# A change to a kernel

A Trainium2 kernel in Tile for eight cores. Each change is traced through the code before it is run; then its result is given, and at the end why.

## The inputs

From the reference program:

~~~python
D_MODEL = 1024
BATCH = 1
SEQ = 256
DEPTH = 1
MIX_WIDTH = D_MODEL
HEAD_DIM = 64
RWKV_WIDTH = MIX_WIDTH // 2
RWKV_HEADS = RWKV_WIDTH // HEAD_DIM
MOBA_WIDTH = MIX_WIDTH - RWKV_WIDTH
MOBA_HEADS = MOBA_WIDTH // HEAD_DIM
DECAY_LORA = 64
ICLR_LORA = 64
GATE_LORA = 128
DECAY_SCALE = math.exp(-0.5)
GN_EPS = 64e-5
MOBA_BLOCK = 256
MOBA_TOPK = 3
MOBA_Q_CHUNK = 32
MEM_LEN = 256
XATTN_HEADS = 4
XATTN_HEAD_DIM = D_MODEL // XATTN_HEADS
D_FF = 4 * D_MODEL
NORM_EPS = 1e-6
RWKV_IN = 3 * RWKV_WIDTH + DECAY_LORA + ICLR_LORA + GATE_LORA
MOBA_IN = 3 * MOBA_WIDTH
IN_WIDTH = RWKV_IN + MOBA_IN
kernel_name = "hymba_rwkv7_moba_xattn_sqrelu"
_drawn_inputs = setup_float32
def setup_float32(seed: int = 0) -> dict:
    key = jax.random.key(0)
    ks = jax.random.split(key, 26)
    L = DEPTH
    f32 = jnp.float32
    nrm = lambda k, shape, s: jax.random.normal(k, shape, f32) * s
    return {
        "x": nrm(ks[0], (BATCH, SEQ, D_MODEL), 1.0),
        "mem": nrm(ks[1], (BATCH, MEM_LEN, D_MODEL), 1.0),
        "norm_mix": 1.0 + nrm(ks[2], (L, D_MODEL), 0.02),
        "w_in": nrm(ks[3], (L, D_MODEL, IN_WIDTH), D_MODEL ** -0.5),
        "rwkv_mu": jax.random.uniform(ks[4], (L, RWKV_IN), f32),
        "rwkv_w0": jax.random.uniform(ks[5], (L, RWKV_WIDTH), f32, -3.0, 1.0),
        "rwkv_w_up": nrm(ks[6], (L, DECAY_LORA, RWKV_WIDTH), 0.1 * DECAY_LORA ** -0.5),
        "rwkv_a0": nrm(ks[7], (L, RWKV_WIDTH), 0.1),
        "rwkv_a_up": nrm(ks[8], (L, ICLR_LORA, RWKV_WIDTH), 0.1 * ICLR_LORA ** -0.5),
        "rwkv_g_up": nrm(ks[9], (L, GATE_LORA, RWKV_WIDTH), GATE_LORA ** -0.5),
        "rwkv_k_k": 0.85 + nrm(ks[10], (L, RWKV_WIDTH), 0.02),
        "rwkv_k_a": 1.0 + nrm(ks[11], (L, RWKV_WIDTH), 0.02),
        "rwkv_r_k": nrm(ks[12], (L, RWKV_HEADS, HEAD_DIM), 0.1),
        "rwkv_ln_w": 1.0 + nrm(ks[13], (L, RWKV_WIDTH), 0.02),
        "rwkv_ln_b": nrm(ks[14], (L, RWKV_WIDTH), 0.01),
        "w_mix_out": nrm(ks[15], (L, MIX_WIDTH, D_MODEL), MIX_WIDTH ** -0.5),
        "norm_xattn": 1.0 + nrm(ks[16], (L, D_MODEL), 0.02),
        "norm_mem": 1.0 + nrm(ks[17], (L, D_MODEL), 0.02),
        "w_xq": nrm(ks[18], (L, D_MODEL, D_MODEL), D_MODEL ** -0.5),
        "w_xkv": nrm(ks[19], (L, D_MODEL, 2 * D_MODEL), D_MODEL ** -0.5),
        "w_xo": nrm(ks[20], (L, D_MODEL, D_MODEL), D_MODEL ** -0.5),
        "norm_ffn": 1.0 + nrm(ks[21], (L, D_MODEL), 0.02),
        "w_ff1": nrm(ks[22], (L, D_MODEL, D_FF), D_MODEL ** -0.5),
        "w_ff2": nrm(ks[23], (L, D_FF, D_MODEL), D_FF ** -0.5),
        "norm_final": 1.0 + nrm(ks[24], (D_MODEL,), 0.02),
    }
def setup_float32(seed=0):
    import zlib
    import numpy as np
    out = dict(_drawn_inputs(seed))
    spreads = {}
    factors = {'norm_mix': 3.729,
     'rwkv_w_up': 8.0,
     'rwkv_a0': 3.055,
     'rwkv_a_up': 3.557,
     'rwkv_k_k': 200.0,
     'rwkv_k_a': 6.699,
     'rwkv_ln_w': 49.143,
     'rwkv_ln_b': 172.425,
     'norm_xattn': 8.0,
     'norm_mem': 8.0,
     'norm_ffn': 16.98,
     'norm_final': 23.547}
    for name, (base, spread) in spreads.items():
        noise = np.random.default_rng([zlib.crc32(name.encode()), seed]).standard_normal(out[name].shape)
        drawn = base * np.exp(spread * noise) if base else spread * noise
        out[name] = __import__('jax').numpy.asarray(drawn.astype(out[name].dtype))
    for name, factor in factors.items():
        out[name] = (out[name] * factor).astype(out[name].dtype)
    return out
def setup_inputs():
    return {k: jnp.asarray(v).astype(jnp.bfloat16) for k, v in setup_float32(0).items()}
~~~

## The kernel

This version passes the check below. Parts that the changes do not touch are left out, as marked.

~~~python
import math
import numpy as np
import ml_dtypes
from concourse import mybir, bass
BF = mybir.dt.bfloat16
F32 = mybir.dt.float32
ACT = mybir.ActivationFunctionType
ALU = mybir.AluOpType
AX = mybir.AxisListType
GROUPS = [list(range(8))]
EPS = 1e-6
GN_EPS = 64e-5
SDEC = 0.5 * math.exp(-0.5)
def input_shard_spec():
    a = ("core_a", "core_b", "hbm")
    return {
        "rwkv_w0": (None, a),
        "rwkv_w_up": (None, None, a),
        "rwkv_a0": (None, a),
        "rwkv_a_up": (None, None, a),
        "rwkv_g_up": (None, None, a),
        "rwkv_k_k": (None, a),
# ... lines 23 to 36 left out
    def blk(n):
        return (i[:, None] // n == i[None, :] // n).astype(np.float32)
    def lev(l):
        return up * (blk(2 ** l) - blk(2 ** (l - 1)))
# ... lines 41 to 51 left out
def kernel(tc, ins, outs):
# ... lines 53 to 59 left out
    with tc.sbuf_pool(name="sb", bufs=1) as sb, tc.psum_pool(name="psp", bufs=6) as pp, \
            tc.psum_pool(name="psq", bufs=2) as pq_:
        def S(shape, dt, name):
            return sb.tile(shape, dt, name=name)
        def PS(name, dt=F32):
            return pp.tile([128, 512 if dt == F32 else 1024], dt, name=name, tag="ps")
        def PX(name, dt=F32):
            return pq_.tile([128, 512 if dt == F32 else 1024], dt, name=name, tag="px")
        mm = nc.tensor.matmul
        TT = nc.vector.tensor_tensor
        TS = nc.vector.tensor_scalar
        STT = nc.vector.scalar_tensor_tensor
        act = nc.scalar.activation
        w_in = ins["w_in"]
        mu = ins["rwkv_mu"]
        hd = pid // 2
        xt = S([128, 2, 1024], BF, "xt")
        ident = S([128, 128], BF, "ident")
# ... lines 78 to 80 left out
        prow2 = S([4, 128], BF, "prow2")
        wl = S([128, 8, 256], BF, "wl")
        wh = {}
        def load_head(nm, base):
            wh[nm] = S([128, 8, 64], BF, "w_" + nm)
            nc.sync.dma_start(
                out=wh[nm][:],
                in_=w_in[0, :, bass.ds(pid * 64 + base, 64)].rearrange("(k p) n -> p k n", p=128))
# ... lines 89 to 104 left out
        gup = S([128, 64], BF, "gup")
        nmem = S([8, 128], BF, "nmem")
# ... lines 107 to 113 left out
        nc.vector.memset(nhalf[:], -0.5)
        uT = S([128, 8, 257], BF, "uT")
        nc.vector.memset(uT[:, :, 0:1], 0.0)
        ones = S([128, 128], F32, "ones")
        nc.vector.memset(ones[:], 1.0)
        cs = S([128, 129], F32, "cs")
        nc.vector.memset(cs[:, 0:1], 0.0)
        rsf = S([128, 257], F32, "rsf")
        nc.vector.memset(rsf[:, 0:1], 0.0)
        rscp = S([128, 129], F32, "rscp")
        nc.vector.memset(rscp[0:64, 0:1], 0.0)
        def pool_loads():
            nc.gpsimd.dma_start(out=gup[:], in_=ins["rwkv_g_up"][0])
            nc.gpsimd.dma_start(out=prow2[3:4, :], in_=mu[0:1, 1664:1792])
            nc.gpsimd.dma_start(out=prow2[0:1, 0:64], in_=ins["rwkv_r_k"][0])
            for i, n in enumerate(("rwkv_ln_w", "rwkv_ln_b")):
                nc.gpsimd.dma_start(out=prow2[1 + i:2 + i, 0:64], in_=ins[n][0:1, :])
            nc.gpsimd.dma_start(out=nmem[:], in_=ins["norm_mem"][0].rearrange("(k p) -> k p", p=128))
        late = S([128, 12, 128], BF, "late")
        lsrc = c_late[:, :].rearrange("p (a b) -> p a b", b=128)
        nc.sync.dma_start(out=late[:, 0:6, :], in_=lsrc[:, 0:6, :])
        load_head("v", 1024)
        cf = S([128, 400], F32, "cf")
        nc.sync.dma_start(out=cf[:], in_=c_f[:, :])
        nc.sync.dma_start(out=late[:, 6:12, :], in_=lsrc[:, 6:12, :])
        gmat, caus, cbd = cf[:, 0:128], cf[:, 128:256], cf[:, 256:384]
        sel = cf[:, 384:400].rearrange("p (a r) -> p a r", r=8)
        obd, m_z1, m_lo, m_rb = late[:, 0, :], late[:, 1, :], late[:, 2, :], late[:, 3, :]
        m_k = late[:, 4:6, :]
        wmqk = S([128, 8, 2, 64], BF, "wmqk")
        wmv = S([128, 8, 64], BF, "wmv")
# ... lines 145 to 164 left out
        def load_gain(n):
            g = S([128, 256], BF, "g_" + n)
            src = ins[n][0] if n != "norm_final" else ins[n]
            for j in range(4):
                nc.sync.dma_start(
                    out=g[32 * j:32 * j + 32, :], in_=src[256 * j:256 * j + 256].unsqueeze(0).broadcast_to([32, 256]))
            gains[n] = g
# ... lines 172 to 175 left out
        def load_kv(i, w):
            return nc.sync.dma_start(
                out=w[:],
                in_=ins["w_xkv"][0, :, bass.ds(hd * 256 + 1024 * i, 256)].rearrange("(k p) n -> p k n", p=128))
        def load_xo(d):
            return nc.sync.dma_start(
                out=wxo[:, d],
                in_=ins["w_xo"][0, 128 * d:128 * d + 128, :].rearrange("p (j b c) -> p j (b c)", j=4, b=2)[
                    :, :, bass.ds((pid % 2) * 128, 128)])
# ... lines 185 to 187 left out
        def after(d, inst):
            tc.add_manual_dep(
                d.ins, inst.ins.name,
                mybir.DependencyInfo(mybir.DependencyClass.Sync, mybir.DependencyReason.DATA), reason="dma order")
        def col(t, i):
            return t[:, i:i + 1]
        ET = mybir.EngineType
        sched = tc.manual_schedule(engines={ET.PE, ET.DVE, ET.Activation, ET.Pool})
        sched.__enter__()
        pw = PX("pwarm")
        def heat(n):
            for _ in range(n):
                mm(pw[:, 0:256], lhsT=warm[:, 0:128], rhs=warm[:], start=True, stop=True)
        def powm(x, name, n):
            r = S([128, n], F32, name)
            nc.gpsimd.tensor_tensor(out=r[:], in0=x, in1=nhalf[:, 0:n], op=ALU.pow)
            return r
        heat(16)
        psn = PS("psn", BF)
        nc.tensor.transpose(psn[:, 0:8], nmix[:], ident[0:8, 0:8])
        gT = S([128, 8], F32, "gT")
        nc.vector.tensor_copy(out=gT[:], in_=psn[:, 0:8])
# ... lines 210 to 215 left out
        def x_rs(b):
            TS(out=msx[:, b:b + 1], in0=ssx[:, b:b + 1], scalar1=1.0 / 1024, scalar2=EPS, op0=ALU.mult, op1=ALU.add)
            nc.gpsimd.tensor_tensor(out=rsx[:, b:b + 1], in0=msx[:, b:b + 1], in1=nhalf[:, 0:1], op=ALU.pow)
# ... lines 219 to 235 left out
        heat(6)
        def zcp(w, name):
            ps = PS("z_" + name)
            for k in range(8):
                for c in range(2):
                    mm(ps[64 * c:64 * c + 64, 0:129], lhsT=w[:, k, :], rhs=uT[:, k, 128 * c:128 * c + 129],
                       start=(k == 0), stop=(k == 7))
            return ps
        def mix_a(ps, n, rst, name):
            zs = S([128, n + 1], F32, "zs_" + name)
            TT(out=zs[:], in0=ps[:, 0:n + 1], in1=rst[:, 0:n + 1], op=ALU.mult)
            return zs
        def mix_b(zs, i, n, dt, name):
            t = S([128, n], F32, "mt_" + name)
            m = S([128, n], dt, "m_" + name)
            act(out=t[:], in_=zs[:, 1:n + 1], func=ACT.Copy, scale=col(OM, i))
            return t, m
        def mix_c(zs, tm, i, n):
            t, m = tm
            STT(out=m[:], in0=zs[:, 0:n], scalar=col(P, i), in1=t[:], op0=ALU.mult, op1=ALU.add)
            return m
# ... lines 257 to 263 left out
        P = S([128, 13], F32, "P")
        OM = S([128, 13], F32, "OM")
        HP = S([128, 13], F32, "HP")
# ... lines 267 to 287 left out
        def spread2_a(src, name, a, b, op0, op1):
            p2 = PX(name + "_p2")
            mm(p2[:, 0:2], lhsT=src, rhs=obd[:, 0:128:64], start=True, stop=True)
            x = S([128, 2], F32, name + "_x")
            TS(out=x[:], in0=p2[:, 0:2], scalar1=a, scalar2=b, op0=op0, op1=op1)
            return powm(x[:], name + "_r", 2)
        def spread2_b(r, name):
            pb = PS(name + "_pb")
            for c in range(2):
                mm(pb[64 * c:64 * c + 64, 0:128], lhsT=r[:, c:c + 1].broadcast_to([128, 64]), rhs=identf[:],
                   start=True, stop=True)
            return pb
        rkk = spread2_a(sq[:], "kk", 1e-24, 1.0, ALU.max, ALU.mult)
        pool_loads()
        twd = S([128, 128], BF, "twd")
        act(out=twd[:], in_=mwd[:], func=ACT.Tanh)
        mad = mix_c(zs_ad, mtad, 4, 128)
        psw = PS("psw")
        mm(psw[:, 0:128], lhsT=wupbd[:], rhs=twd[:], start=True, stop=True)
        psa = PX("psa")
        mm(psa[:, 0:128], lhsT=aupbd[:], rhs=mad[:], start=True, stop=True)
        th = S([128, 128], F32, "th")
        act(out=th[:], in_=psw[:, 0:128], func=ACT.Tanh, scale=0.5, bias=col(HP, 5))
        zs_r = mix_a(pz_r, 128, rscp, "r")
        ta = S([128, 128], F32, "ta")
        act(out=ta[:], in_=psa[:, 0:128], func=ACT.Tanh, scale=0.5, bias=col(HP, 6))
        inv = spread2_b(rkk, "kk")
        nc.vector.tensor_tensor_scan(
            out=cs[:, 1:129], data0=ones[:], data1=th[:], initial=0.0, op0=ALU.add, op1=ALU.add)
        cb = S([128, 2], F32, "cb")
        TS(out=cb[:, 0:1], in0=cs[:, 64:65], scalar1=SDEC, scalar2=None, op0=ALU.mult)
        TS(out=cb[:, 1:2], in0=cs[:, 64:65], scalar1=-SDEC, scalar2=None, op0=ALU.mult)
        EW = S([128, 129], F32, "EW")
        EWi = S([128, 128], F32, "EWi")
        emid = S([128, 1], F32, "emid")
        act(out=EW[:], in_=cs[:], func=ACT.Exp, scale=-SDEC, bias=cb[:, 0:1])
        act(out=EWi[:], in_=cs[:, 1:129], func=ACT.Exp, scale=SDEC, bias=cb[:, 1:2])
        mtr = mix_b(zs_r, 0, 128, F32, "r")
        act(out=emid[:], in_=cs[:, 64:65], func=ACT.Exp, scale=-SDEC)
        kkn = S([128, 128], F32, "kkn")
        STT(out=kkn[:], in0=mk[:], scalar=col(P, 7), in1=inv[:, 0:128], op0=ALU.mult, op1=ALU.mult)
        b2 = S([128, 128], F32, "b2")
        STT(out=b2[:], in0=ta[:], scalar=1.0, in1=kkn[:], op0=ALU.add, op1=ALU.mult)
        ar = S([128, 2, 128], BF, "ar")
        STT(out=ar[:, 0, :], in0=kkn[:], scalar=-1.0, in1=EW[:, 0:128], op0=ALU.mult, op1=ALU.mult)
        be = S([128, 128], BF, "be")
        TT(out=be[:], in0=b2[:], in1=EWi[:], op=ALU.mult)
        ka = S([128, 128], F32, "ka")
        nc.gpsimd.tensor_scalar(out=ka[:], in0=ta[:], scalar1=col(HP, 8), scalar2=C0[:], op0=ALU.mult, op1=ALU.add)
        kp = S([128, 128], F32, "kp")
        nc.gpsimd.tensor_tensor(out=kp[:], in0=mk[:], in1=ka[:], op=ALU.mult)
        kap = S([128, 128], BF, "kap")
        nc.gpsimd.tensor_tensor(out=kap[:], in0=kp[:], in1=EWi[:], op=ALU.mult)
        pz_v = zcp(wh["v"], "v")
        zs_v = mix_a(pz_v, 128, rscp, "v")
        mtv = mix_b(zs_v, 2, 128, F32, "v")
        mr = mix_c(zs_r, mtr, 0, 128)
        TT(out=ar[:, 1, :], in0=mr[:], in1=EW[:, 1:129], op=ALU.mult)
        mv = mix_c(zs_v, mtv, 2, 128)
        Z1, M, RB, RA = [None] * 2, [None] * 2, [None] * 2, [None] * 2
        pas, pks, AKRK = [], [], []
        for c in range(2):
            s = slice(64 * c, 64 * c + 64)
            pa = PS(f"pa{c}")
            mm(pa[:, 128:256], lhsT=be[s, :], rhs=ar[s, 0, :], start=True, stop=True)
            mm(pa[:, 0:128], lhsT=ar[s, 0, :], rhs=be[s, :], start=True, stop=True)
            pas.append(pa)
        psv = PX("psv")
        for c in range(2):
            z = S([128, 128], BF, f"z1_{c}")
# ... lines 358 to 379 left out
        side = []
        def add(fn):
            side.append(fn)
        def run(n=1):
            for _ in range(n):
                if side:
                    side.pop(0)()
        G = {}
        @add
        def _():
            nc.gpsimd.tensor_copy(out=prow2[0:3, 64:128], in_=prow2[0:3, 0:64])
            psp2 = PX("pspar2", BF)
            nc.tensor.transpose(psp2[:, 0:4], prow2[:], ident[0:4, 0:4])
            nc.vector.tensor_copy(out=P[:, 9:13], in_=psp2[:, 0:4])
            nc.gpsimd.tensor_scalar(
                out=OM[:, 12:13], in0=P[:, 12:13], scalar1=-1.0, scalar2=1.0, op0=ALU.mult, op1=ALU.add)
            G["gd"] = PX("psgd")
            for k in range(8):
                mm(G["gd"][:, 0:257], lhsT=wl[:, k, 128:256], rhs=uT[:, k, :], start=(k == 0), stop=(k == 7))
        @add
        def _():
            G["bon"] = S([128, 128], BF, "bon")
            nc.gpsimd.tensor_scalar(out=kp[:], in0=kp[:], scalar1=col(P, 9), scalar2=None, op0=ALU.mult)
            nc.gpsimd.tensor_tensor(out=G["bon"][:], in0=mr[:], in1=kp[:], op=ALU.mult)
            zs = mix_a(G["gd"], 256, rsf, "gd")
            tm = mix_b(zs, 12, 256, F32, "gd")
            G["z"] = (zs, tm)
        @add
        def _():
            G["pqk"] = PX("pqk")
            for k in range(8):
                mm(G["pqk"][:, 0:256], lhsT=wmqk[:, k, :, :], rhs=uT[:, k, 1:257], start=(k == 0), stop=(k == 7))
            mgd = mix_c(*G["z"], 12, 256)
            tg = S([128, 256], F32, "tg")
            act(out=tg[:], in_=mgd[:], func=ACT.Tanh, scale=0.5)
            G["sg"] = S([128, 256], BF, "sg")
            nc.gpsimd.tensor_scalar(out=G["sg"][:], in0=tg[:], scalar1=0.5, scalar2=0.5, op0=ALU.mult, op1=ALU.add)
        mq = S([64, 256], BF, "mq")
        mkk = S([64, 256], BF, "mkk")
        mvt = S([128, 2, 64], BF, "mvt")
        @add
        def _():
            TT(out=mq[:], in0=G["pqk"][0:64, 0:256], in1=rsf[0:64, 1:257], op=ALU.mult)
        @add
        def _():
            G["pmv"] = PX("pmv")
            for b in range(2):
                for k in range(8):
                    mm(G["pmv"][:, 64 * b:64 * b + 64], lhsT=uT[:, k, 1 + 128 * b:129 + 128 * b], rhs=wmv[:, k, :],
                       start=(k == 0), stop=(k == 7))
            TT(out=mkk[:], in0=G["pqk"][64:128, 0:256], in1=rsf[64:128, 1:257], op=ALU.mult)
        @add
        def _():
            for b in range(2):
                act(out=mvt[:, b, :], in_=G["pmv"][:, 64 * b:64 * b + 64], func=ACT.Copy, scale=col(rsx, b))
            G["pg"] = PX("psg")
            for c in range(2):
                mm(G["pg"][64 * c:64 * c + 64, 0:128], lhsT=gup[:], rhs=G["sg"][:, 128 * c:128 * c + 128],
                   start=True, stop=True)
            mm(G["pg"][:, 128:256], lhsT=obd, rhs=G["bon"][:], start=True, stop=True)
# ... lines 440 to 444 left out
        def _():
            act(out=glw[:], in_=G["pg"][:, 0:128], func=ACT.Copy, scale=col(P, 10))
            nc.scalar.copy(out=gg[:], in_=G["pg"][:, 0:128])
            TT(out=bv[:], in0=G["pg"][:, 128:256], in1=mv[:], op=ALU.mult)
            nc.gpsimd.tensor_scalar(out=bv[:], in0=bv[:], scalar1=col(P, 11), scalar2=None, op0=ALU.add)
            nc.gpsimd.tensor_tensor(out=bg[:], in0=bv[:], in1=gg[:], op=ALU.mult)
        ysend = S([128, 256], BF, "ysend")
        A = [dict(), dict()]
        def att1(b):
            w = 128 * (b + 1)
            A[b]["ps"] = pss = PX(f"pss{b}")
            mm(pss[:, 0:w], lhsT=mq[:, 128 * b:128 * b + 128], rhs=mkk[:, 0:w], start=True, stop=True)
        def att2(b):
            w = 128 * (b + 1)
            pss = A[b]["ps"]
            A[b]["sc"] = sc = S([128, w], F32, f"sc{b}")
            TT(out=sc[:, w - 128:w], in0=pss[:, w - 128:w], in1=caus, op=ALU.add)
            if b:
                nc.scalar.copy(out=sc[:, 0:128], in_=pss[:, 0:128])
            mx = S([128, 1], F32, f"mx{b}")
            nc.vector.tensor_reduce(out=mx[:], in_=sc[:], axis=AX.X, op=ALU.max, negate=True)
            A[b]["mx"] = mx8 = S([128, 1], F32, f"mx8{b}")
            nc.gpsimd.tensor_scalar(out=mx8[:], in0=mx[:], scalar1=0.125, scalar2=None, op0=ALU.mult)
        def att3(b):
            w = 128 * (b + 1)
            A[b]["pe"] = pe = S([128, w], F32, f"pe{b}")
            A[b]["sm"] = sm = S([128, 1], F32, f"sm{b}")
            act(out=pe[:], in_=A[b]["sc"][:], func=ACT.Exp, bias=A[b]["mx"][:], scale=0.125, accum_out=sm[:])
            ri = S([128, 1], F32, f"ri{b}")
            nc.vector.reciprocal(out=ri[:], in_=sm[:])
            A[b]["pn"] = pn = S([128, w], BF, f"pn{b}")
            nc.gpsimd.tensor_scalar(out=pn[:], in0=pe[:], scalar1=ri[:], scalar2=None, op0=ALU.mult)
        def att4(b):
            w = 128 * (b + 1)
            ppt = PX(f"ppt{b}", BF)
            for i in range(b + 1):
                nc.tensor.transpose(ppt[:, 128 * i:128 * i + 128], A[b]["pn"][:, 128 * i:128 * i + 128], ident[:])
            A[b]["pT"] = pT = S([128, w], BF, f"pT{b}")
            nc.scalar.copy(out=pT[:], in_=ppt[:, 0:w])
        def att5(b):
            po = PX(f"po{b}")
            for i in range(b + 1):
                mm(po[64:128, 0:128], lhsT=mvt[:, i, :], rhs=A[b]["pT"][:, 128 * i:128 * i + 128],
                   start=(i == 0), stop=(i == b))
            nc.scalar.copy(out=ysend[64:128, 128 * b:128 * b + 128], in_=po[64:128, 0:128])
        for f, b in ((att1, 0), (att1, 1), (att2, 0), (att3, 0), (att2, 1), (att3, 1), (att4, 0), (att5, 0), (att4, 1),
                     (att5, 1)):
            side.append(lambda f=f, b=b: f(b))
        gM = S([128, 8], F32, "gM")
        mT = S([128, 8, 256], BF, "mT")
        wqT = S([128, 2, 8, 128], BF, "wqT")
        rsmf = S([128, 256], F32, "rsmf")
        QK = S([128, 8, 256], BF, "QK")
        VO = S([128, 2, 512], BF, "VO")
        KV = {"K": S([128, 2, 256], BF, "KT"), "V": S([128, 2, 256], BF, "VT")}
        rsm = S([128, 2], F32, "rsm")
        ssm = S([128, 2], F32, "ssm")
        @add
        def _():
            pmn = PX("pmn", BF)
            nc.tensor.transpose(pmn[:, 0:8], nmem[:], ident[0:8, 0:8])
            nc.vector.tensor_copy(out=gM[:], in_=pmn[:, 0:8])
        def mem_sq(b):
            junk = S([128, 1024], BF, f"mjunk{b}")
            act(out=junk[:], in_=memt[:, b, :], func=ACT.Square, accum_out=ssm[:, b:b + 1])
            if b:
                ms = S([128, 2], F32, "msm")
                nc.gpsimd.tensor_scalar(
                    out=ms[:], in0=ssm[:], scalar1=1.0 / 1024, scalar2=EPS, op0=ALU.mult, op1=ALU.add)
                nc.gpsimd.tensor_tensor(out=rsm[:], in0=ms[:], in1=nhalf[:], op=ALU.pow)
        def mem_t(k):
            pt = PX(f"m_pt{k}", BF)
            for b in range(2):
                nc.tensor.transpose(pt[:, 128 * b:128 * b + 128], memt[:, b, 128 * k:128 * k + 128], ident[:])
            if k % 2:
                act(out=mT[:, k, :], in_=pt[:, 0:256], func=ACT.Copy, scale=col(gM, k))
            else:
                TS(out=mT[:, k, :], in0=pt[:, 0:256], scalar1=col(gM, k), scalar2=None, op0=ALU.mult)
        def mem_rs():
            pms = PX("pms")
            for b in range(2):
                mm(pms[:, 128 * b:128 * b + 128], lhsT=rsm[:, b:b + 1].broadcast_to([128, 128]), rhs=identf[:],
                   start=True, stop=True)
            nc.scalar.copy(out=rsmf[:], in_=pms[:, 0:256])
        def wq_t(d):
            pt = PX(f"wq_pt{d}", BF)
            for k in range(8):
                nc.tensor.transpose(pt[:, 128 * k:128 * k + 128], wxq[:, k, 128 * d:128 * d + 128], ident[:])
            nc.vector.tensor_copy(out=wqT[:, d, 0:4, :], in_=pt[:, 0:512].rearrange("p (k f) -> p k f", k=4))
            nc.scalar.copy(out=wqT[:, d, 4:8, :], in_=pt[:, 512:1024].rearrange("p (k f) -> p k f", k=4))
        def kv_p(nm, d):
            w = wxk if nm == "K" else wxv
            pk_ = PX(f"p{nm}{d}")
            for k in range(8):
                mm(pk_[:, 0:256], lhsT=w[:, k, 128 * d:128 * d + 128], rhs=mT[:, k, :], start=(k == 0), stop=(k == 7))
            TT(out=KV[nm][:, d, :], in0=pk_[:, 0:256], in1=rsmf[:], op=ALU.mult)
        def qk_p(k2):
            pa_ = PX(f"pQK{k2}")
            for q in range(2):
                for d in range(2):
                    mm(pa_[:, 256 * q:256 * q + 256], lhsT=wqT[:, d, 2 * k2 + q, :], rhs=KV["K"][:, d, :],
                       start=(d == 0), stop=(d == 1))
            e = nc.scalar.copy if k2 % 2 else nc.vector.tensor_copy
            e(out=QK[:, 2 * k2:2 * k2 + 2, :], in_=pa_[:].rearrange("p (q m) -> p q m", q=2))
        def vo_p(mb):
            pv_ = PX(f"pVO{mb}")
            for d in range(2):
                mm(pv_[:], lhsT=KV["V"][:, d, 128 * mb:128 * mb + 128], rhs=wxo[:, d].rearrange("p j c -> p (j c)"),
                   start=(d == 0), stop=(d == 1))
            e = nc.scalar.copy if mb else nc.vector.tensor_copy
            e(out=VO[:, mb, :], in_=pv_[:])
        memside = [lambda b=b: mem_sq(b) for b in range(2)] + [lambda k=k: mem_t(k) for k in range(8)]
        memside += [mem_rs, lambda: wq_t(0), lambda: wq_t(1), lambda: kv_p("K", 0), lambda: kv_p("K", 1)]
        memside += [lambda k=k: qk_p(k) for k in range(4)]
        valside = [lambda: kv_p("V", 0), lambda: kv_p("V", 1), lambda: vo_p(0), lambda: vo_p(1)]
        IZ = [None] * 2
        for l in range(1, 8):
            nIZ, nM, nRA = [None] * 2, [None] * 2, [None] * 2
            for c in range(2):
                if l < 7:
                    pA = PS(f"pA{c}_{l}")
                    mm(pA[:, 0:128], lhsT=ident[:], rhs=ident[:], start=True, stop=False)
                    if l == 1:
                        mm(pA[:, 0:128], lhsT=M[c][:], rhs=ident[:], start=False, stop=False)
                        mm(pA[:, 0:128], lhsT=M[c][:], rhs=Z1[c][:], start=False, stop=True)
                    else:
                        mm(pA[:, 0:128], lhsT=M[c][:], rhs=IZ[c][:], start=False, stop=True)
                    nIZ[c] = S([128, 128], BF, f"iz{c}_{l + 1}")
# ... lines 573 to 582 left out
            if l == 1:
                for c in range(2):
                    p0 = PX(f"pr{c}")
                    mm(p0[:, 0:64], lhsT=AKRK[c][:, 0, :], rhs=Vt[:, c, :], start=True, stop=True)
                    nc.scalar.copy(out=RA[c][:, 0:64], in_=p0[:, 0:64])
            for c in range(2):
                w = 64 * (c + 1)
                pC = PX(f"pC{c}_{l}")
                if l == 1:
                    mm(pC[:, 0:w], lhsT=ident[:], rhs=RA[c][:], start=True, stop=False)
                    mm(pC[:, 0:w], lhsT=Z1[c][:], rhs=RA[c][:], start=False, stop=True)
                else:
                    mm(pC[:, 0:w], lhsT=IZ[c][:], rhs=RA[c][:], start=True, stop=True)
                nRA[c] = S([128, w], BF, f"ra{c}_{l}")
                if c == 0:
                    nc.vector.tensor_copy(out=nRA[c][:], in_=pC[:, 0:w])
                else:
                    nc.scalar.copy(out=nRA[c][:], in_=pC[:, 0:w])
            IZ, M, RA = nIZ, nM, nRA
            if l == 1:
                for c in range(2):
                    rb = S([128, 128], BF, f"rb_{c}")
                    TT(out=rb[:], in0=pks[c][:, 256:384], in1=m_rb, op=ALU.mult)
                    RB[c] = rb
                    TT(out=AKRK[c][:, 1, :], in0=pks[c][:, 128:256], in1=m_k[:, 1, :], op=ALU.mult)
                bks = S([128, 2, 128], BF, "bks")
                nc.gpsimd.tensor_scalar(
                    out=bks[:, 0, :], in0=be[:], scalar1=EW[:, 128:129], scalar2=0.5, op0=ALU.mult, op1=ALU.mult)
                nc.gpsimd.tensor_scalar(
                    out=bks[:, 1, :], in0=kap[:], scalar1=EW[:, 128:129], scalar2=None, op0=ALU.mult)
            elif l == 4:
                pbk = PX("pbk", BF)
                for i in range(2):
                    nc.tensor.transpose(pbk[:, 128 * i:128 * i + 128], bks[:, i, :], ident[:])
                bkt = S([128, 2, 64], BF, "bkt")
                nc.scalar.copy(out=bkt[:], in_=pbk[:, 0:256].rearrange("p (a b) -> p a b", b=128)[:, :, 0:64])
            else:
                run(2)
        pst = PS("pst")
        mm(pst[64:128, 0:64], lhsT=bkt[:, 1, :], rhs=Vt[:, 0, :], start=True, stop=False)
        mm(pst[64:128, 0:64], lhsT=bkt[:, 0, :], rhs=RA[0][:], start=False, stop=True)
        ST = S([128, 64], BF, "ST")
        TS(out=ST[64:128, :], in0=pst[64:128, 0:64], scalar1=emid[64:128, :], scalar2=None, op0=ALU.mult)
        ph = PS("ph")
        mm(ph[64:128, 0:128], lhsT=RA[1][:, 64:128], rhs=RB[1][:], start=True, stop=True)
        HT = S([128, 128], BF, "HT")
        TT(out=HT[64:128, :], in0=ph[64:128, 0:128], in1=ar[64:128, 1, :], op=ALU.add)
        py = PS("py")
        mm(py[0:64, 0:128], lhsT=Vt[:, 0, :], rhs=AKRK[0][:, 1, :], start=True, stop=False)
        mm(py[0:64, 0:128], lhsT=RA[0][:], rhs=RB[0][:], start=False, stop=True)
        mm(py[64:128, 0:128], lhsT=Vt[:, 1, :], rhs=AKRK[1][:, 1, :], start=True, stop=False)
        mm(py[64:128, 0:128], lhsT=RA[1][:, 0:64], rhs=RB[1][:], start=False, stop=False)
        mm(py[64:128, 0:128], lhsT=ST[64:128, :], rhs=HT[64:128, :], start=False, stop=True)
        run(2)
        ysq = S([128, 128], BF, "ysq")
        act(out=ysq[:], in_=py[:, 0:128], func=ACT.Square)
        yg = S([128, 128], F32, "yg")
        TT(out=yg[:], in0=py[:, 0:128], in1=glw[:], op=ALU.mult)
        rgn = spread2_a(ysq[:], "gn", 1.0 / 64, GN_EPS, ALU.mult, ALU.add)
        run(20)
        yrs = spread2_b(rgn, "gn")
        yn = S([128, 128], F32, "yn")
        TT(out=yn[:], in0=yg[:], in1=yrs[:, 0:128], op=ALU.mult)
        for c in range(2):
            s = slice(64 * c, 64 * c + 64)
            TT(out=ysend[0:64, 128 * c:128 * c + 128], in0=yn[s, :], in1=bg[s, :], op=ALU.add)
        sched.__exit__(None, None, None)
        yall = S([128, 8, 32], BF, "yall")
        with tc.collective(replica_groups=GROUPS, shared_outs=[yall[:]], sems=1) as cc:
            inc = cc.remote_dma_broadcast_einops(
                yall[:], ysend[:].rearrange("p (s f) -> p s f", f=32),
                remote_sem=cc.sems[0], rearrange="R p S f -> S p R f")
            cc.wait_inc(cc.sems[0], inc, acquire=[yall[:]])
        def project(lhs, w, name):
            ps = PS("pj_" + name)
            for k in range(8):
                for j in range(4):
                    mm(ps[32 * j:32 * j + 32, 0:256], lhsT=lhs(k), rhs=w[:, k, 256 * j:256 * j + 256],
                       start=(k == 0), stop=(k == 7))
            return ps
        def mean_sq(h, name, out=None):
            junk = S([128, 256], BF, name + "_j")
            part = S([128, 1], F32, name + "_part")
            act(out=junk[:], in_=h[:], func=ACT.Square, accum_out=part[:])
            pt = PS(name + "_pt")
            mm(pt[:, 0:1], lhsT=gmat, rhs=part[:], start=True, stop=True)
            ms = None
            if out is None:
                ms = S([128, 1], F32, name + "_ms")
                out = ms[:]
            TS(out=out, in0=pt[:, 0:1], scalar1=1.0 / 1024, scalar2=EPS, op0=ALU.mult, op1=ALU.add)
            return ms
        def turned(src, name):
            pt = PS(name + "_ptr", BF)
            for hh in range(2):
                nc.tensor.transpose(pt[:, 128 * hh:128 * hh + 128], src[:, 128 * hh:128 * hh + 128], ident[:])
            return pt
        def turn(src, name, eng):
            pt = turned(src, name)
            o = S([128, 2, 4, 32], BF, name + "_T")
            nc.vector.tensor_copy(out=o[:], in_=pt[:, 0:256].rearrange("p (h j t) -> p h j t", h=2, j=4))
            return o
        def gained(h, n):
            o = S([128, 256], BF, "hg_" + n)
            TT(out=o[:], in0=h[:], in1=gains[n][:], op=ALU.mult)
            return o
        flag = S([128, 2], BF, "flag")
        i_y = nc.gpsimd.tensor_copy(out=flag[:, 0:1], in_=yall[:, 0, 0:1])
        after(load_kv(1, wxv), i_y)
        for d in range(2):
            after(load_xo(d), i_y)
        load_gain("norm_ffn")
        load_gain("norm_final")
        for f in memside:
            f()
        pm = project(lambda k: yall[:, k, :], wmix, "mix")
        h1 = S([128, 256], F32, "h1")
        TT(out=h1[:], in0=pm[:, 0:256], in1=xres[:], op=ALU.add)
        hpay = S([128, 256], BF, "hpay")
        pht = turned(gained(h1, "norm_xattn"), "hT")
        ms1 = mean_sq(h1, "n1")
        nc.vector.tensor_copy(
            out=hpay[:, 0:256].rearrange("p (t j h) -> p h j t", j=4, h=2),
            in_=pht[:, 0:256].rearrange("p (h j t) -> p h j t", h=2, j=4))
        hall = S([128, 8, 256], BF, "hall")
        mall = S([128, 8, 1], F32, "mall")
        with tc.collective(replica_groups=GROUPS, shared_outs=[hall[:], mall[:]], sems=2) as cc:
            inc0 = cc.remote_dma_broadcast_einops(
                mall[:], ms1[:], remote_sem=cc.sems[0], repeat="R p f -> S p R f")
            inc = cc.remote_dma_broadcast_einops(
                hall[:], hpay[:], remote_sem=cc.sems[1], repeat="R p f -> S p R f")
# ... lines 714 to 716 left out
        i_h = nc.gpsimd.tensor_tensor(
            out=msel[:], in0=mall[:].rearrange("p r o -> p o r").broadcast_to([128, 2, 8]),
            in1=sel, op=ALU.mult)
        after(nc.sync.dma_start(out=wf1[:], in_=ins["w_ff1"][0].rearrange("(k p) n -> p k n", p=128)), i_h)
        after(nc.sync.dma_start(out=wf2[:], in_=ins["w_ff2"][0].rearrange("(k p) n -> p k n", p=128)), i_h)
        mst = S([128, 2], F32, "mst")
        nc.vector.tensor_reduce(out=mst[:], in_=msel[:], axis=AX.X, op=ALU.add)
        rst = powm(mst[:], "rst", 2)
        r16 = S([128, 2], F32, "r16")
        nc.gpsimd.tensor_scalar(out=r16[:], in0=rst[:], scalar1=1.0 / 16, scalar2=None, op0=ALU.mult)
        def hl(tt, k):
            return hall[:, 4 * tt:4 * tt + 4, 0:256].rearrange("p r (t k) -> p r t k", k=8)[:, :, :, k]
        eT = S([128, 2, 2, 128], BF, "eT")
        for f in valside:
            f()
        for tt in range(2):
            psx = PS(f"psx{tt}")
            for k in range(8):
                mm(psx[:, 0:256], lhsT=hl(tt, k), rhs=QK[:, k, :], start=(k == 0), stop=(k == 7))
            xmx = S([128, 1], F32, f"xmx{tt}")
            nc.vector.tensor_reduce(out=xmx[:], in_=psx[:, 0:256], axis=AX.X, op=ALU.max, negate=True)
            nb = S([128, 1], F32, f"nb{tt}")
            TT(out=nb[:], in0=xmx[:], in1=r16[:, tt:tt + 1], op=ALU.mult)
            xe = S([128, 256], F32, f"xe{tt}")
            xsm = S([128, 1], F32, f"xsm{tt}")
# ... lines 742 to 749 left out
        for tt in range(2):
# ... lines 751 to 756 left out
            o = xpart[:, 4 * tt:4 * tt + 4, :]
            i_ = pxo[:].rearrange("p (s c) -> p s c", s=4)
            if tt == 0:
                nc.vector.tensor_copy(out=o, in_=i_)
            else:
                nc.scalar.copy(out=o, in_=i_)
        xrecv = S([128, 8, 128], BF, "xrecv")
        with tc.collective(replica_groups=GROUPS, shared_outs=[xrecv[:]], sems=1) as cc:
            inc = cc.remote_dma_broadcast_einops(
                xrecv[:], xpart[:], remote_sem=cc.sems[0], rearrange="R p S f -> S p R f")
            cc.wait_inc(cc.sems[0], inc, acquire=[xrecv[:]])
        pxs = PS("pxs")
        for h in range(4):
            mm(pxs[:, 0:256], lhsT=ident[:], rhs=xrecv[:, 2 * h:2 * h + 2, :], start=(h == 0), stop=(h == 3))
        h2 = S([128, 256], F32, "h2")
        TT(out=h2[:], in0=pxs[:, 0:256], in1=h1[:], op=ALU.add)
        fT = turn(gained(h2, "norm_ffn"), "fT", 0)
        ms2 = mean_sq(h2, "n2")
        rq2 = S([128, 1], F32, "rq2")
        nc.vector.reciprocal(out=rq2[:], in_=ms2[:])
        fall = S([128, 8, 256], BF, "fall")
        with tc.collective(replica_groups=GROUPS, shared_outs=[fall[:]], sems=1) as cc:
            inc = cc.remote_dma_broadcast_einops(
                fall[:], fT[:].rearrange("p h j t -> p (h j t)"), remote_sem=cc.sems[0], repeat="R p f -> S p R f")
            cc.wait_inc(cc.sems[0], inc, acquire=[fall[:]])
        fv = fall[:].rearrange("p r (h j t) -> p r h j t", h=2, j=4)
        aT = S([128, 4, 8, 32], BF, "aT")
        pgs = [PS(f"pg{s2}") for s2 in range(4)]
        def ff1(i):
            pf = PX(f"pf{i}")
            for k in range(8):
                mm(pf[:, 0:256], lhsT=wf1[:, k, 128 * i:128 * i + 128], rhs=fv[:, :, k % 2, k // 2, :],
                   start=(k == 0), stop=(k == 7))
            rl = S([128, 256], F32, f"rl{i}")
            act(out=rl[:], in_=pf[:, 0:256], func=ACT.Relu)
            TT(out=aT[:, i].rearrange("p r t -> p (r t)"), in0=rl[:], in1=rl[:], op=ALU.mult)
        def ff2(i):
            for s_ in range(8):
                for j in range(4):
                    mm(pgs[s_ // 2][32 * j:32 * j + 32, 256 * (s_ % 2):256 * (s_ % 2) + 256], lhsT=aT[:, i, s_, :],
                       rhs=wf2[:, i, 256 * j:256 * j + 256], start=(i == 0 and s_ % 2 == 0), stop=(i == 3 and s_ % 2 == 1))
# ... lines 798 to 806 left out
        for s2 in range(4):
            pf = pgs[s2]
            if s2 % 2 == 0:
                nc.vector.tensor_copy(out=fpart[:, 2 * s2:2 * s2 + 2, :], in_=pf[:].rearrange("p (a b) -> p a b", a=2))
            else:
                nc.scalar.copy(out=fpart[:, 2 * s2:2 * s2 + 2, :], in_=pf[:].rearrange("p (a b) -> p a b", a=2))
        frecv = S([128, 8, 256], BF, "frecv")
        with tc.collective(replica_groups=GROUPS, shared_outs=[frecv[:]], sems=1) as cc:
            inc = cc.remote_dma_broadcast_einops(
                frecv[:], fpart[:], remote_sem=cc.sems[0], rearrange="R p S f -> S p R f")
            cc.wait_inc(cc.sems[0], inc, acquire=[frecv[:]])
        pr = PS("pr")
        for r in range(8):
            mm(pr[:, 0:256], lhsT=ident[:], rhs=frecv[:, r, :], start=(r == 0), stop=(r == 7))
        h3 = S([128, 256], F32, "h3")
        STT(out=h3[:], in0=pr[:, 0:256], scalar=rq2[:], in1=h2[:], op0=ALU.mult, op1=ALU.add)
        rs3 = powm(mean_sq(h3, "n3")[:], "rs3", 1)
        fin = S([128, 256], BF, "fin")
# ... lines 825 to 829 left out
            cc.wait_inc(cc.sems[0], inc, acquire=[finall[:]])
        for j in range(4):
            eng = nc.sync if j % 2 == 0 else nc.scalar
            eng.dma_start(
                out=outs[0][0, :, 256 * j:256 * j + 256].rearrange("(r t) c -> t r c", t=32),
                in_=finall[32 * j:32 * j + 32, :, :])
~~~

## The check

Each version is built for the chip and then run in the instruction-level simulator with its race detector on. The run must end, and the outputs must be finite and agree with the reference within bounds. A version can fail by a data race, a semaphore race, a deadlock, NaN or inf, wrong values, a read of memory that it has not written, or a refusal by the build. The simulator fills memory that was never written with NaN and refuses most reads of bytes that still belong to an earlier tile. Tile gives a tile its slot at its first write; tiles of one tag take their slots in the order in which the code first writes them, while other ready work may be reordered; a deadlock over slots is found when the kernel is built.

## Change 1, to the kernel above

~~~diff
--- before.py
+++ after.py
@@ -122,13 +122,12 @@
         nc.vector.memset(rsf[:, 0:1], 0.0)
         rscp = S([128, 129], F32, "rscp")
         nc.vector.memset(rscp[0:64, 0:1], 0.0)
-        def pool_loads():
-            nc.gpsimd.dma_start(out=gup[:], in_=ins["rwkv_g_up"][0])
-            nc.gpsimd.dma_start(out=prow2[3:4, :], in_=mu[0:1, 1664:1792])
-            nc.gpsimd.dma_start(out=prow2[0:1, 0:64], in_=ins["rwkv_r_k"][0])
-            for i, n in enumerate(("rwkv_ln_w", "rwkv_ln_b")):
-                nc.gpsimd.dma_start(out=prow2[1 + i:2 + i, 0:64], in_=ins[n][0:1, :])
-            nc.gpsimd.dma_start(out=nmem[:], in_=ins["norm_mem"][0].rearrange("(k p) -> k p", p=128))
+        nc.sync.dma_start(out=prow2[3:4, :], in_=mu[0:1, 1664:1792])
+        nc.sync.dma_start(out=gup[:], in_=ins["rwkv_g_up"][0])
+        nc.sync.dma_start(out=prow2[0:1, 0:64], in_=ins["rwkv_r_k"][0])
+        for i, n in enumerate(("rwkv_ln_w", "rwkv_ln_b")):
+            nc.sync.dma_start(out=prow2[1 + i:2 + i, 0:64], in_=ins[n][0:1, :])
+        nc.sync.dma_start(out=nmem[:], in_=ins["norm_mem"][0].rearrange("(k p) -> k p", p=128))
         late = S([128, 12, 128], BF, "late")
         lsrc = c_late[:, :].rearrange("p (a b) -> p a b", b=128)
         nc.sync.dma_start(out=late[:, 0:6, :], in_=lsrc[:, 0:6, :])
@@ -194,8 +193,8 @@
         ET = mybir.EngineType
         sched = tc.manual_schedule(engines={ET.PE, ET.DVE, ET.Activation, ET.Pool})
         sched.__enter__()
-        pw = PX("pwarm")
         def heat(n):
+            pw = PX("pwarm")
             for _ in range(n):
                 mm(pw[:, 0:256], lhsT=warm[:, 0:128], rhs=warm[:], start=True, stop=True)
         def powm(x, name, n):
@@ -298,7 +297,6 @@
                    start=True, stop=True)
             return pb
         rkk = spread2_a(sq[:], "kk", 1e-24, 1.0, ALU.max, ALU.mult)
-        pool_loads()
         twd = S([128, 128], BF, "twd")
         act(out=twd[:], in_=mwd[:], func=ACT.Tanh)
         mad = mix_c(zs_ad, mtad, 4, 128)
@@ -311,7 +309,17 @@
         zs_r = mix_a(pz_r, 128, rscp, "r")
         ta = S([128, 128], F32, "ta")
         act(out=ta[:], in_=psa[:, 0:128], func=ACT.Tanh, scale=0.5, bias=col(HP, 6))
+        pz_v = zcp(wh["v"], "v")
         inv = spread2_b(rkk, "kk")
+        nc.gpsimd.tensor_copy(out=prow2[0:3, 64:128], in_=prow2[0:3, 0:64])
+        psp2 = PX("pspar2", BF)
+        nc.tensor.transpose(psp2[:, 0:4], prow2[:], ident[0:4, 0:4])
+        nc.vector.tensor_copy(out=P[:, 9:13], in_=psp2[:, 0:4])
+        nc.gpsimd.tensor_scalar(
+            out=OM[:, 12:13], in0=P[:, 12:13], scalar1=-1.0, scalar2=1.0, op0=ALU.mult, op1=ALU.add)
+        pgd = PX("psgd")
+        for k in range(8):
+            mm(pgd[:, 0:257], lhsT=wl[:, k, 128:256], rhs=uT[:, k, :], start=(k == 0), stop=(k == 7))
         nc.vector.tensor_tensor_scan(
             out=cs[:, 1:129], data0=ones[:], data1=th[:], initial=0.0, op0=ALU.add, op1=ALU.add)
         cb = S([128, 2], F32, "cb")
@@ -338,12 +346,13 @@
         nc.gpsimd.tensor_tensor(out=kp[:], in0=mk[:], in1=ka[:], op=ALU.mult)
         kap = S([128, 128], BF, "kap")
         nc.gpsimd.tensor_tensor(out=kap[:], in0=kp[:], in1=EWi[:], op=ALU.mult)
-        pz_v = zcp(wh["v"], "v")
         zs_v = mix_a(pz_v, 128, rscp, "v")
         mtv = mix_b(zs_v, 2, 128, F32, "v")
         mr = mix_c(zs_r, mtr, 0, 128)
         TT(out=ar[:, 1, :], in0=mr[:], in1=EW[:, 1:129], op=ALU.mult)
         mv = mix_c(zs_v, mtv, 2, 128)
+        zs_gd = mix_a(pgd, 256, rsf, "gd")
+        mtgd = mix_b(zs_gd, 12, 256, F32, "gd")
         Z1, M, RB, RA = [None] * 2, [None] * 2, [None] * 2, [None] * 2
         pas, pks, AKRK = [], [], []
         for c in range(2):
@@ -387,33 +396,19 @@
         G = {}
         @add
         def _():
-            nc.gpsimd.tensor_copy(out=prow2[0:3, 64:128], in_=prow2[0:3, 0:64])
-            psp2 = PX("pspar2", BF)
-            nc.tensor.transpose(psp2[:, 0:4], prow2[:], ident[0:4, 0:4])
-            nc.vector.tensor_copy(out=P[:, 9:13], in_=psp2[:, 0:4])
-            nc.gpsimd.tensor_scalar(
-                out=OM[:, 12:13], in0=P[:, 12:13], scalar1=-1.0, scalar2=1.0, op0=ALU.mult, op1=ALU.add)
-            G["gd"] = PX("psgd")
-            for k in range(8):
-                mm(G["gd"][:, 0:257], lhsT=wl[:, k, 128:256], rhs=uT[:, k, :], start=(k == 0), stop=(k == 7))
-        @add
-        def _():
             G["bon"] = S([128, 128], BF, "bon")
             nc.gpsimd.tensor_scalar(out=kp[:], in0=kp[:], scalar1=col(P, 9), scalar2=None, op0=ALU.mult)
             nc.gpsimd.tensor_tensor(out=G["bon"][:], in0=mr[:], in1=kp[:], op=ALU.mult)
-            zs = mix_a(G["gd"], 256, rsf, "gd")
-            tm = mix_b(zs, 12, 256, F32, "gd")
-            G["z"] = (zs, tm)
         @add
         def _():
-            G["pqk"] = PX("pqk")
-            for k in range(8):
-                mm(G["pqk"][:, 0:256], lhsT=wmqk[:, k, :, :], rhs=uT[:, k, 1:257], start=(k == 0), stop=(k == 7))
-            mgd = mix_c(*G["z"], 12, 256)
+            mgd = mix_c(zs_gd, mtgd, 12, 256)
             tg = S([128, 256], F32, "tg")
             act(out=tg[:], in_=mgd[:], func=ACT.Tanh, scale=0.5)
             G["sg"] = S([128, 256], BF, "sg")
             nc.gpsimd.tensor_scalar(out=G["sg"][:], in0=tg[:], scalar1=0.5, scalar2=0.5, op0=ALU.mult, op1=ALU.add)
+            G["pqk"] = PX("pqk")
+            for k in range(8):
+                mm(G["pqk"][:, 0:256], lhsT=wmqk[:, k, :, :], rhs=uT[:, k, 1:257], start=(k == 0), stop=(k == 7))
         mq = S([64, 256], BF, "mq")
         mkk = S([64, 256], BF, "mkk")
         mvt = S([128, 2, 64], BF, "mvt")
@@ -487,7 +482,7 @@
                 mm(po[64:128, 0:128], lhsT=mvt[:, i, :], rhs=A[b]["pT"][:, 128 * i:128 * i + 128],
                    start=(i == 0), stop=(i == b))
             nc.scalar.copy(out=ysend[64:128, 128 * b:128 * b + 128], in_=po[64:128, 0:128])
-        for f, b in ((att1, 0), (att1, 1), (att2, 0), (att3, 0), (att2, 1), (att3, 1), (att4, 0), (att5, 0), (att4, 1),
+        for f, b in ((att1, 0), (att2, 0), (att3, 0), (att1, 1), (att2, 1), (att3, 1), (att4, 0), (att5, 0), (att4, 1),
                      (att5, 1)):
             side.append(lambda f=f, b=b: f(b))
         gM = S([128, 8], F32, "gM")
@@ -499,8 +494,7 @@
         KV = {"K": S([128, 2, 256], BF, "KT"), "V": S([128, 2, 256], BF, "VT")}
         rsm = S([128, 2], F32, "rsm")
         ssm = S([128, 2], F32, "ssm")
-        @add
-        def _():
+        def mem_g():
             pmn = PX("pmn", BF)
             nc.tensor.transpose(pmn[:, 0:8], nmem[:], ident[0:8, 0:8])
             nc.vector.tensor_copy(out=gM[:], in_=pmn[:, 0:8])
@@ -553,11 +547,13 @@
                    start=(d == 0), stop=(d == 1))
             e = nc.scalar.copy if mb else nc.vector.tensor_copy
             e(out=VO[:, mb, :], in_=pv_[:])
-        memside = [lambda b=b: mem_sq(b) for b in range(2)] + [lambda k=k: mem_t(k) for k in range(8)]
-        memside += [mem_rs, lambda: wq_t(0), lambda: wq_t(1), lambda: kv_p("K", 0), lambda: kv_p("K", 1)]
+        memside = [mem_g] + [lambda k=k: mem_t(k) for k in range(8)]
+        memside += [lambda b=b: mem_sq(b) for b in range(2)]
+        memside += [lambda: wq_t(0), lambda: wq_t(1), mem_rs, lambda: kv_p("K", 0), lambda: kv_p("K", 1)]
         memside += [lambda k=k: qk_p(k) for k in range(4)]
         valside = [lambda: kv_p("V", 0), lambda: kv_p("V", 1), lambda: vo_p(0), lambda: vo_p(1)]
         IZ = [None] * 2
+        PLAN = {1: 2, 2: 2, 3: 2, 4: 2, 5: 1, 6: 2, 7: 2}
         for l in range(1, 8):
             nIZ, nM, nRA = [None] * 2, [None] * 2, [None] * 2
             for c in range(2):
@@ -587,7 +583,7 @@
                     nc.scalar.copy(out=RA[c][:, 0:64], in_=p0[:, 0:64])
             for c in range(2):
                 w = 64 * (c + 1)
-                pC = PX(f"pC{c}_{l}")
+                pC = (PX if l < 4 else PS)(f"pC{c}_{l}")
                 if l == 1:
                     mm(pC[:, 0:w], lhsT=ident[:], rhs=RA[c][:], start=True, stop=False)
                     mm(pC[:, 0:w], lhsT=Z1[c][:], rhs=RA[c][:], start=False, stop=True)
@@ -599,25 +595,25 @@
                 else:
                     nc.scalar.copy(out=nRA[c][:], in_=pC[:, 0:w])
             IZ, M, RA = nIZ, nM, nRA
+            if l in (2, 3):
+                c = l - 2
+                rb = S([128, 128], BF, f"rb_{c}")
+                TT(out=rb[:], in0=pks[c][:, 256:384], in1=m_rb, op=ALU.mult)
+                RB[c] = rb
+                TT(out=AKRK[c][:, 1, :], in0=pks[c][:, 128:256], in1=m_k[:, 1, :], op=ALU.mult)
             if l == 1:
-                for c in range(2):
-                    rb = S([128, 128], BF, f"rb_{c}")
-                    TT(out=rb[:], in0=pks[c][:, 256:384], in1=m_rb, op=ALU.mult)
-                    RB[c] = rb
-                    TT(out=AKRK[c][:, 1, :], in0=pks[c][:, 128:256], in1=m_k[:, 1, :], op=ALU.mult)
                 bks = S([128, 2, 128], BF, "bks")
                 nc.gpsimd.tensor_scalar(
                     out=bks[:, 0, :], in0=be[:], scalar1=EW[:, 128:129], scalar2=0.5, op0=ALU.mult, op1=ALU.mult)
                 nc.gpsimd.tensor_scalar(
                     out=bks[:, 1, :], in0=kap[:], scalar1=EW[:, 128:129], scalar2=None, op0=ALU.mult)
-            elif l == 4:
+            if l == 5:
                 pbk = PX("pbk", BF)
                 for i in range(2):
                     nc.tensor.transpose(pbk[:, 128 * i:128 * i + 128], bks[:, i, :], ident[:])
                 bkt = S([128, 2, 64], BF, "bkt")
                 nc.scalar.copy(out=bkt[:], in_=pbk[:, 0:256].rearrange("p (a b) -> p a b", b=128)[:, :, 0:64])
-            else:
-                run(2)
+            run(PLAN[l])
         pst = PS("pst")
         mm(pst[64:128, 0:64], lhsT=bkt[:, 1, :], rhs=Vt[:, 0, :], start=True, stop=False)
         mm(pst[64:128, 0:64], lhsT=bkt[:, 0, :], rhs=RA[0][:], start=False, stop=True)
@@ -633,20 +629,21 @@
         mm(py[64:128, 0:128], lhsT=Vt[:, 1, :], rhs=AKRK[1][:, 1, :], start=True, stop=False)
         mm(py[64:128, 0:128], lhsT=RA[1][:, 0:64], rhs=RB[1][:], start=False, stop=False)
         mm(py[64:128, 0:128], lhsT=ST[64:128, :], rhs=HT[64:128, :], start=False, stop=True)
-        run(2)
+        run(1)
         ysq = S([128, 128], BF, "ysq")
         act(out=ysq[:], in_=py[:, 0:128], func=ACT.Square)
         yg = S([128, 128], F32, "yg")
         TT(out=yg[:], in0=py[:, 0:128], in1=glw[:], op=ALU.mult)
         rgn = spread2_a(ysq[:], "gn", 1.0 / 64, GN_EPS, ALU.mult, ALU.add)
-        run(20)
+        run(30)
+        for f in memside[0:3]:
+            f()
         yrs = spread2_b(rgn, "gn")
         yn = S([128, 128], F32, "yn")
         TT(out=yn[:], in0=yg[:], in1=yrs[:, 0:128], op=ALU.mult)
         for c in range(2):
             s = slice(64 * c, 64 * c + 64)
             TT(out=ysend[0:64, 128 * c:128 * c + 128], in0=yn[s, :], in1=bg[s, :], op=ALU.add)
-        sched.__exit__(None, None, None)
         yall = S([128, 8, 32], BF, "yall")
         with tc.collective(replica_groups=GROUPS, shared_outs=[yall[:]], sems=1) as cc:
             inc = cc.remote_dma_broadcast_einops(
@@ -693,8 +690,9 @@
             after(load_xo(d), i_y)
         load_gain("norm_ffn")
         load_gain("norm_final")
-        for f in memside:
+        for f in memside[3:]:
             f()
+        heat(8)
         pm = project(lambda k: yall[:, k, :], wmix, "mix")
         h1 = S([128, 256], F32, "h1")
         TT(out=h1[:], in0=pm[:, 0:256], in1=xres[:], op=ALU.add)
@@ -704,6 +702,9 @@
         nc.vector.tensor_copy(
             out=hpay[:, 0:256].rearrange("p (t j h) -> p h j t", j=4, h=2),
             in_=pht[:, 0:256].rearrange("p (h j t) -> p h j t", h=2, j=4))
+        for f in valside:
+            f()
+        heat(8)
         hall = S([128, 8, 256], BF, "hall")
         mall = S([128, 8, 1], F32, "mall")
         with tc.collective(replica_groups=GROUPS, shared_outs=[hall[:], mall[:]], sems=2) as cc:
@@ -727,8 +728,6 @@
         def hl(tt, k):
             return hall[:, 4 * tt:4 * tt + 4, 0:256].rearrange("p r (t k) -> p r t k", k=8)[:, :, :, k]
         eT = S([128, 2, 2, 128], BF, "eT")
-        for f in valside:
-            f()
         for tt in range(2):
             psx = PS(f"psx{tt}")
             for k in range(8):
@@ -760,6 +759,7 @@
                 nc.vector.tensor_copy(out=o, in_=i_)
             else:
                 nc.scalar.copy(out=o, in_=i_)
+        heat(10)
         xrecv = S([128, 8, 128], BF, "xrecv")
         with tc.collective(replica_groups=GROUPS, shared_outs=[xrecv[:]], sems=1) as cc:
             inc = cc.remote_dma_broadcast_einops(
@@ -774,6 +774,7 @@
         ms2 = mean_sq(h2, "n2")
         rq2 = S([128, 1], F32, "rq2")
         nc.vector.reciprocal(out=rq2[:], in_=ms2[:])
+        heat(18)
         fall = S([128, 8, 256], BF, "fall")
         with tc.collective(replica_groups=GROUPS, shared_outs=[fall[:]], sems=1) as cc:
             inc = cc.remote_dma_broadcast_einops(
@@ -810,6 +811,7 @@
                 nc.vector.tensor_copy(out=fpart[:, 2 * s2:2 * s2 + 2, :], in_=pf[:].rearrange("p (a b) -> p a b", a=2))
             else:
                 nc.scalar.copy(out=fpart[:, 2 * s2:2 * s2 + 2, :], in_=pf[:].rearrange("p (a b) -> p a b", a=2))
+        heat(18)
         frecv = S([128, 8, 256], BF, "frecv")
         with tc.collective(replica_groups=GROUPS, shared_outs=[frecv[:]], sems=1) as cc:
             inc = cc.remote_dma_broadcast_einops(
@@ -833,3 +835,4 @@
             eng.dma_start(
                 out=outs[0][0, :, 256 * j:256 * j + 256].rearrange("(r t) c -> t r c", t=32),
                 in_=finall[32 * j:32 * j + 32, :, :])
+        sched.__exit__(None, None, None)
~~~

### Trace

1. Hunks in order.
- Small loads (`gup`, `prow2`, `nmem`) move from gpsimd to sync, issued early; the `pool_loads()` call goes.
- `heat` now takes a fresh `PX("pwarm")` per call (tag px, 2 slots).
- `pz_v` (tag ps, 6 slots) is written earlier; `psp2`, `P[:, 9:13]`, `OM[:, 12:13]`, `pgd` (px) move ahead of the scan.
- `zs_gd`, `mtgd` move after `mv`.
- The first side function is removed; `pqk` is written after `mix_c`.
- Attention order: att1(1) now follows att3(0).
- `mem_g` leaves `side`; `memside` is reordered; `PLAN` is added.
- `pC` uses ps for l ≥ 4.
- The reads of `pks[c]` move from l=1 to l=2 and l=3; `pbk` moves to l=5; `run(PLAN[l])` runs at every level.
- `run(1)`, `run(30)`, `memside[0:3]` come before the first collective.
- `valside` moves earlier; new `heat` calls are added; `sched.__exit__` moves to the end.

2. Are the sync loads legal? The sources are bf16 and the tiles are BF, so there is no cast and no accumulate. The Trainium skill (DMA: Bandwidth & Descriptors) ties only cast and accumulate to GpSimd among these features. `gup`, `nmem` are declared above the new lines. `prow2` is read at that point, so it too is declared in printed line `prow2 = S([4, 128], BF, "prow2")`. The loads are legal.

3. Is `prow2` full before the transpose? Row 3 is written over 128 columns, rows 0 to 2 over 0:64 by DMA, and 64:128 by the gpsimd copy directly ahead of the transpose. `P[:, 9:13]` and `OM[:, 12:13]` are written before `mix_b(zs_gd, 12, ...)` reads `col(OM, 12)`. All bytes have a writer.

4. The px tag before the loop. Order of first writes from kk_p2 on: kk_p2, psa, psp2, pgd, psv. No px tile is first written between pgd and that read. No cycle here.

5. The ps tag before the loop. `pz_v` is now live from before `inv` until `mix_a(pz_v, ...)`. At its write, psw has been read by `th` and pz_r by `zs_r`. Live: pz_v, then kk_pb, two of six. This closes.

6. Where are `pks` allocated? Lines 358 to 379 are left out, as are lines 573 to 582 inside the level loop, so the tag of `pks` and any further ps tiles per level are not printed. What the printed lines allow: `pks[c]` are read at columns 256:384 and both are live across `p0 = PX(f"pr{c}")` and `pC = PX(...)` at l=1 in the passing code, with the reads after those writes. Two live px tiles would leave no slot for `p0`, so at most one is px; and one px tile would now live to l=2 or l=3. The loop over c gives both the same tag unless it branches on c, which leaves ps.

7. Does the longer life of `pks` exhaust ps? At l=1 and l=2 both `pks` hold a bank, leaving four. At l=3 only `pks[1]` does, leaving five. The printed ps tiles per level are pA0 and pA1, each copied to `nIZ[c]` within the level. At l=1 the passing code has the same two `pks` live over the same loop body, so the body fits in four slots, or recycles within them by earlier reads. l=2 has the same shape with fewer matmuls. `pas` are consumed to form `Z1` and `M` before the loop. `pC` stays px for l < 4, so it joins ps only after both `pks` are released. At l ≥ 4 each pC is copied to `nRA[c]` directly. Slots go to whichever is free, so the count holds.

8. The px tag through the side list. Side order: 0 bon, 1 sg+pqk, 2 mq, 3 pmv+mkk, 4 mvt+pg, 5 glw/bv, 6 att1(0), 7 att2(0), 8 att3(0), 9 att1(1), 10 att2(1), 11 att3(1), 12 att4(0), 13 att5(0), 14 att4(1), 15 att5(1).
- l=1: pr0, pr1, pC0, pC1 are each read at once. run(2) gives 0 and 1; pqk becomes live.
- l=2: one slot is free. pC0_2 is written, read by the DVE copy, released; pC1_2 takes that slot, read by ScalarE. Both reads precede the later PE writes in code. run(2): 2, then 3. pmv takes the free slot, and `mkk` is pqk's last read.
- l=3: pmv is live, pC0_3 and pC1_3 cycle through the other slot. run(2): 4 reads pmv and writes pg; 5 reads pg.
- l=4: run(2): pss0 written, read by att2(0).
- l=5: pbk written and copied; run(1): att3(0), no PSUM.
- l=6: pss1 written and read. l=7: att3(1), att4(0) with ppt0 copied.
- run(1): att5(0). Then gn_p2, run(30): 14, 15; then pmn, m_pt0, m_pt1.
Never more than two are live, and every release comes from an instruction earlier in code than the write that waits for it.

9. Moved reads. `RB[0]`, `RB[1]`, `AKRK[c][:, 1, :]` are written at l=2, 3 and first read at `ph` and `py` after the loop. `p0` reads only `AKRK[c][:, 0, :]`. `bkt` from l=5 is read at `pst`. `kp` is scaled in place by side 0 after `kap` read it; `bks` uses `kap`. `glw`, `bg` come from side 5 at l=3, ahead of `yg`. `ysend[64:128]` is complete after run(30).

10. `memside` order: `gM` before `mem_t`; `mem_sq(1)` writes `rsm` before `mem_rs`, which precedes `kv_p`. `memt` is already loaded by earlier code in left-out lines. `valside` needs `wxv`, `wxo`, whose loads are traced above it, plus `mT` and `rsmf`. Values are unchanged.

11. `heat` with fresh tiles. Each pwarm is only written, never read, and is released after its last matmul. At heat(8), heat(10), heat(18) no px tile is held by a later reader: pQK, pVO and pf are read within their functions. Repeated `start=True` writes to its own bank touch no open group. `pxo` is read before heat(10).

12. The manual schedule now spans the collectives. Each of PE, DVE, ACT and Pool keeps code order. A fixed order consistent with code order cannot form a data cycle on one core. Across cores, every send is traced before its `wait_inc`, and all cores run the same program. `i_y` on Pool waits for `yall`, then `mem_sq` Pool work follows; the `wxv` load waits on `i_y`. Whether the builder accepts a collective inside this schedule, the Trainium skill does not say. The exit stays inside the pool context by indentation.

13. Weighing. No printed line leads to a failure. The riskiest new access is the late read of `pks[1]` at l=3, closed by `pC = (PX if l < 4 else PS)`, which keeps ps pressure down until that release. The px budget at l=2 and l=3 is tight, with one free slot, but closes by immediate copies. Remaining risk lies in unprinted ps tiles and in the schedule over collectives, either of which would show as a deadlock or refusal at build. The forecast is a pass.

Verdict before the run: it passes the check (chance of passing: 60 in 100).

### Result

The version passed the check.

## Why change 1 passed

A near version deadlocked:

~~~text
concourse.bass_interp.DeadlockException: Deadlock detected!
Tile pC0_5_708 (needed by I-709, InstMatmult from kernel.py::591) is waiting for a slot of tag 'px' of pool 'psq' (bufs=2); all of that tag's slots are held by pss0_686, pss1_688.
If the tiles on a line above must be live at the same time, raise bufs= for their tag or give some of them another tag.
Core 0, ins I-711, InstTensorCopy from kernel.py::594 deadlocked waiting for instruction I-709, InstMatmult from kernel.py::591 to complete in instruction I-711
Core 0, ins I-713, InstMatmult from kernel.py::591 deadlocked waiting for instruction I-709, InstMatmult from kernel.py::591 to start in instruction I-713
[cut]
~~~

From that version to this one:

~~~diff
--- before.py
+++ after.py
@@ -483,5 +483,5 @@
                    start=(i == 0), stop=(i == b))
             nc.scalar.copy(out=ysend[64:128, 128 * b:128 * b + 128], in_=po[64:128, 0:128])
-        for f, b in ((att1, 0), (att1, 1), (att2, 0), (att3, 0), (att2, 1), (att3, 1), (att4, 0), (att5, 0), (att4, 1),
+        for f, b in ((att1, 0), (att2, 0), (att3, 0), (att1, 1), (att2, 1), (att3, 1), (att4, 0), (att5, 0), (att4, 1),
                      (att5, 1)):
             side.append(lambda f=f, b=b: f(b))
@@ -584,5 +584,5 @@
             for c in range(2):
                 w = 64 * (c + 1)
-                pC = PX(f"pC{c}_{l}")
+                pC = (PX if l < 4 else PS)(f"pC{c}_{l}")
                 if l == 1:
                     mm(pC[:, 0:w], lhsT=ident[:], rhs=RA[c][:], start=True, stop=False)
~~~

The weak place is tag `px`: `tc.psum_pool(name="psq", bufs=2)` gives two slots, and the manual schedule keeps code order on each engine that it lists. The deciding rule is the slot rule stated with the check: a tile takes its slot at its first write, so the instruction that frees a slot must not come later on a blocked queue.

`PLAN` pops two side items per level up to l=4, so side 6 and 7 run at the end of l=4. In the near version these are att1(0) and att1(1). They write pss0 and pss1 and fill both slots. Their readers, `att2(0)` and `att2(1)`, come after the l=5 body. The next px write is `PX(f"pC{c}_{l}")` at l=5. The message names exactly this: pC0_5_708 waits on `px`, held by pss0_686 and pss1_688. The DVE copy I-711 waits on I-709, and att2's DVE reads come later in code.

Two lines differ. The order `(att1, 0), (att2, 0), (att3, 0), (att1, 1)` makes each pss read within the `run` that writes it (l=4, l=6), so neither pss tile is held across a level. `(PX if l < 4 else PS)` takes pC0_5 out of `px`. Both edits act on the reported wait, and no run with only one of them is shown. The simulator pass settles nothing about the chip.

The trace in hindsight. Step 8 decided it: its side order and per-level count recount correctly, at most two px tiles live, pss0 read at l=4 and pss1 at l=6. Step 13 ranked the risk elsewhere, on the late `pks[1]` read, and credited the `pC` line with easing ps; the near run shows the fault lay in `px`, with pss0 and pss1 held together. One wording is false and has no bearing on the result: step 2 says `prow2` is read at the new lines, but those loads write it. Steps 4 to 7, 10 and 11 rested on left-out lines. Step 6 inferred the tag of `pks`, and no printed line shows step 7's claim that `pas` are consumed before the loop. Step 12 left open the schedule over collectives. The result settles, for the build and simulator, that ps suffices and that the schedule over collectives is accepted.

To carry over. When deferred work is re-interleaved into a loop under a manual schedule, list per level which tiles of each small PSUM tag are live. Check that, where tiles fill all slots of that tag, at least one of them has its last reader earlier in code than the next first write of that tag.
